# A change to a kernel

A Trainium2 kernel in raw Bass. Each change is traced through the code before it is run; then its result is given, and at the end why.

## The inputs

From the reference program:

~~~python
D_MODEL = 1024
BATCH = 1
SEQ = 512
DEPTH = 1
DEC_BATCH = 1
DEC_SEQ = 32
PAST_LEN = 128
CHUNK = 64
QBLOCK = 128
H_D = 4
DK_D = 64
DV_D = 128
H_R = 4
DK_R = 128
DV_R = 128
MIX_WIDTH = H_D * DV_D + H_R * DV_R
IN_COLS = 2 * H_D * 2 * DK_D + H_D * DV_D + 2 * H_R * DK_R + 2 * H_R * DV_R
N_MEM = 256
H_X = 4
HD_X = D_MODEL // H_X
PEER_HEADS = 8
N_KEYS = 128
N_EXPERTS = N_KEYS * N_KEYS
PEER_TOPK = 16
D_KEY = 256
PEER_BLOCK = 256
EPS = 1e-6
kernel_name = 'hybrid_diffattn_retnet_peer_stream_step'
_drawn_inputs = setup_inputs
def setup_inputs(seed: int = 0) -> dict:
    key = jax.random.key(seed)
    ks = jax.random.split(key, 32)
    nrm = lambda k, shape, s: jax.random.normal(k, shape, jnp.float32) * s
    gain = lambda k, shape: 1.0 + 0.01 * jax.random.normal(k, shape, jnp.float32)
    return {
        'x_prompt': nrm(ks[0], (BATCH, SEQ, D_MODEL), 1.0),
        'x_sample': nrm(ks[1], (DEC_BATCH, DEC_SEQ, D_MODEL), 1.0),
        'mem_prompt': nrm(ks[2], (BATCH, N_MEM, D_MODEL), 1.0),
        'cache_da_k': nrm(ks[3], (DEPTH, DEC_BATCH, PAST_LEN, H_D, 2, DK_D), 1.0),
        'cache_da_v': nrm(ks[4], (DEPTH, DEC_BATCH, PAST_LEN, H_D, DV_D), 1.0),
        'state_ret': nrm(ks[5], (DEPTH, DEC_BATCH, H_R, DK_R, DV_R), 1.0),
        'cache_mem_k': nrm(ks[6], (DEPTH, DEC_BATCH, N_MEM, H_X, HD_X), 1.0),
        'cache_mem_v': nrm(ks[7], (DEPTH, DEC_BATCH, N_MEM, H_X, HD_X), 1.0),
        'g_mix': gain(ks[8], (DEPTH, D_MODEL)),
        'w_in': nrm(ks[9], (DEPTH, D_MODEL, IN_COLS), D_MODEL ** -0.5),
        'lam_q1': nrm(ks[10], (DEPTH, DK_D), 0.1),
        'lam_k1': nrm(ks[11], (DEPTH, DK_D), 0.1),
        'lam_q2': nrm(ks[12], (DEPTH, DK_D), 0.1),
        'lam_k2': nrm(ks[13], (DEPTH, DK_D), 0.1),
        'g_da': gain(ks[14], (DEPTH, H_D, DV_D)),
        'g_ret': gain(ks[15], (DEPTH, H_R, DV_R)),
        'w_out': nrm(ks[16], (DEPTH, MIX_WIDTH, D_MODEL), MIX_WIDTH ** -0.5),
        'g_cross': gain(ks[17], (DEPTH, D_MODEL)),
        'g_mem': gain(ks[18], (DEPTH, D_MODEL)),
        'w_xq': nrm(ks[19], (DEPTH, D_MODEL, D_MODEL), D_MODEL ** -0.5),
        'w_xk': nrm(ks[20], (DEPTH, D_MODEL, D_MODEL), D_MODEL ** -0.5),
        'w_xv': nrm(ks[21], (DEPTH, D_MODEL, D_MODEL), D_MODEL ** -0.5),
        'w_xo': nrm(ks[22], (DEPTH, D_MODEL, D_MODEL), D_MODEL ** -0.5),
        'g_ffn': gain(ks[23], (DEPTH, D_MODEL)),
        'w_pq': nrm(ks[24], (DEPTH, D_MODEL, PEER_HEADS * D_KEY), D_MODEL ** -0.5),
        'peer_k1': nrm(ks[25], (DEPTH, PEER_HEADS, N_KEYS, D_KEY // 2), (D_KEY // 2) ** -0.5),
        'peer_k2': nrm(ks[26], (DEPTH, PEER_HEADS, N_KEYS, D_KEY // 2), (D_KEY // 2) ** -0.5),
        'peer_u': nrm(ks[27], (DEPTH, N_EXPERTS, D_MODEL), D_MODEL ** -0.5),
        'peer_v': nrm(ks[28], (DEPTH, N_EXPERTS, D_MODEL), PEER_HEADS ** -0.5),
        'g_final': gain(ks[29], (D_MODEL,)),
    }
def setup_inputs(seed=0):
    import zlib
    import numpy as np
    out = dict(_drawn_inputs(seed))
    spreads = {}
    factors = {'g_mix': 2.877,
     'lam_q1': 5.719,
     'g_da': 19.953,
     'g_ret': 5.601,
     'g_cross': 8.0,
     'g_mem': 5.785,
     'g_ffn': 29.264,
     'g_final': 34.167,
     'cache_da_k': 7.273,
     'cache_da_v': 8.0}
    for name, (base, spread) in spreads.items():
        noise = np.random.default_rng([zlib.crc32(name.encode()), seed]).standard_normal(out[name].shape)
        drawn = base * np.exp(spread * noise) if base else spread * noise
        out[name] = __import__('jax').numpy.asarray(drawn.astype(out[name].dtype))
    for name, factor in factors.items():
        out[name] = (out[name] * factor).astype(out[name].dtype)
    return out
~~~

## The kernel

This version passes the check below. Parts that the changes do not touch are left out, as marked.

~~~python
from contextlib import ExitStack
import numpy as np
import concourse.bass as bass
from concourse import mybir
ALU = mybir.AluOpType
ACT = mybir.ActivationFunctionType
AX_X = mybir.AxisListType.X
F32 = mybir.dt.float32
F32R = mybir.dt.float32r
BF16 = mybir.dt.bfloat16
U32 = mybir.dt.uint32
P = 128
D = 1024
C = D // P
TP, TS = 512, 32
T = TP + TS
HT = T // 2
TILES = [(0, 128), (128, 128), (256, 128), (384, 128), (512, 32)]
NT = len(TILES)
HEADS = 4
DK = 64
PAST = 128
CHUNK = 64
MEM = 256
PH = 8
KEYS = 128
TOPK = 16
EPS = 1e-6
LAM_INIT = 0.8 - 0.6
NEG = -1e30
FLOOR = -3.0e38
SLOPE8, G_DA, G_RET, GAMMA_L, GAMMA_LS, TAIL, TAIL_S = range(7)
NPAR = 8
QD, KD, VD, QR, KR, VR, GR = range(7)
NB_IN = 7
MK, MV, XQ = 0, 2, 4
NB_X = 6
SLOTS = 7
(U_MK0, U_QR, U_KR, U_MK1, U_VR, U_VRT, U_GR, U_MV, U_KT, U_QD, U_KD, U_VD, U_VDT,
 TURN) = 0, 1, 3, 5, 6, 8, 10, 12, 14, 16, 18, 20, 22, 24
U_FIRST = 8
def block_number(i, b):
    return i * 7 + {QD: 0, KD: 1, VD: 2, KR: 3, QR: 4, VR: 5, GR: 6}[b]
HALF_SLOT = {QD: 0, KD: 1, VD: 0, KR: 1, QR: 0, VR: 0, GR: 1}
N_WO = 7 * HEADS
N_XQ = N_WO + C
N_XO = N_XQ + 2 * HEADS
FRONT = N_XO + C
S_QR, S_MK0, S_KR, S_MK1, S_VR, S_GR, S_MV0 = range(7)
S_MV1, S_QD, S_KD, S_VD = range(4)
RAW_SLOT = {QD: S_QD, KD: S_KD, VD: S_VD, QR: S_QR, KR: S_KR, VR: S_VR, GR: S_GR}
XO_SLOT = [4, 5, 2, 3, 0, 1, 2, 3]
XO_TURN = [HEADS + 5, HEADS + 5] + [2 * HEADS + 3] * 4 + [2 * HEADS + 4] * 2
PQ_TURN = [2 * HEADS + 4, 2 * HEADS + 4, 2 * HEADS + 5, 2 * HEADS + 5]
GROUP = 4
TOK8 = 8
CTOK = GROUP * TOK8
NCHUNK = T // CTOK
U2_GROUPS = NCHUNK
U3_GROUPS = 2
U1_GROUPS = KEYS // GROUP - U2_GROUPS - U3_GROUPS
NPQ = 2 * PH
class Plan:
    def __init__(self, nc, start):
        self.nc, self.end, self.start_of = nc, start, {}
    def place(self, name, shape, dt=F32):
        at = -(-self.end // 32) * 32
        self.start_of[name] = at
        self.end = at + (2 if dt == BF16 else 4) * int(np.prod(shape[1:]))
        return self.nc.alloc_sbuf_tensor_at(name, shape, dt, offset=at)
class Steps:
    def __init__(self, eng, sem):
        self.eng, self.sem, self.here = eng, sem, 0
    def restart(self):
        self.eng.sem_clear(self.sem)
        self.here = 0
    def link(self, ins):
        ins.then_inc(self.sem, 1)
        self.here += 1
        self.eng.wait_ge(self.sem, self.here)
def encoder_step(nc, d):
    with ExitStack() as whole:
        def sem(name):
            return whole.enter_context(nc.semaphore(name))
        plan = Plan(nc, nc.sbuf_base)
        xT = plan.place("xT", [P, C, T])
        sq = plan.place("sq", [P, 2, T])
# ... lines 88 to 97 left out
        lam = plan.place("lam", [P, 4])
        wring = plan.place("wring", [P, SLOTS, C, P])
        bank = [whole.enter_context(nc.psum_tensor(f"bank{b}", [P, 512], F32)) for b in range(8)]
        x_landed = [sem(f"x_landed{p}") for p in range(4)]
# ... lines 102 to 133 left out
        unit_done, unit_taken = sem("unit_done"), sem("unit_taken")
        hi_ready, lo_ready = sem("hi_ready"), sem("lo_ready")
        hc_ready, hhi_ready = sem("hc_ready"), sem("hhi_ready")
        pk_landed = [sem("pk_landed0"), sem("pk_landed1")]
# ... lines 138 to 143 left out
        mixed_high, mixed_low, last_low = sem("mixed_high"), sem("mixed_low"), sem("last_low")
        g_stored = [sem("g_stored0"), sem("g_stored1")]
        wf_ready, whi_ready = sem("wf_ready"), sem("whi_ready")
        ag_landed = [sem("ag_landed0"), sem("ag_landed1")]
# ... lines 148 to 150 left out
        us = [halves.place(n, [P, 2, C, P], F32R) for n in ("u_hi", "u_lo")]
        front = Plan(nc, halves.end)
        def fr(name, shape, dt=F32):
            return front.place(name, shape, dt)
# ... lines 155 to 165 left out
        S = fr("S", [P, 2, 2, TP])
# ... lines 167 to 178 left out
        E = fr("E", [P, 2, MEM])
# ... lines 180 to 218 left out
        vs = [[pl.place(f"v_{n}{p}", [P, GROUP, D], F32R) for n in ("hi", "lo")]
              for p, pl in ((0, over_gates), (1, over_first))]
# ... lines 221 to 228 left out
        def half(h):
            return slice(h * HT, (h + 1) * HT)
        def tile_cols(t):
            return slice(TILES[t][0], TILES[t][0] + TILES[t][1])
        CONSTS = [(ident, "ident"), (ones, "ones"), (eps, "eps"), (gains, "gains"), (par, "par"),
                  (iota, "iota"), (lam_in, "lam"), (dist, "dist"), (decay, "decay"),
                  (cross_scale, "cross_scale")]
        NCONST = 16 * (len(CONSTS) + 1)
        NORM_MIX, NORM_MEM, NORM_CROSS, NORM_FFN, NORM_FINAL = range(5)
        MIXED_EARLY = [c for c in range(C) if c % HEADS < HEADS - 1]
        MIXED_LAST = [HEADS - 1, 2 * HEADS - 1]
        CROSS_EARLY, CROSS_LAST = list(range(2 * (HEADS - 1))), [2 * HEADS - 2, 2 * HEADS - 1]
        def made(i, u):
            return i * TURN + (U_FIRST + u + 1)
        def room(i, u):
            return i * TURN + (U_FIRST + u + 1)
        def in_sbuf(i, u):
            return i * TURN + (U_FIRST + u + 3)
        def results_stored(eng):
            eng.wait_ge(kd_stored, 16 + 16 * HEADS)
            eng.wait_ge(vd_stored, 32 + 32 * HEADS)
            eng.wait_ge(st_stored, 32 + 32 * HEADS)
            eng.wait_ge(mk_stored, 16 + 16 * HEADS)
            eng.wait_ge(mv_stored, 16 + 16 * HEADS)
        @block.sync
        def _(sp):
# ... lines 255 to 263 left out
            def weights(slot, src):
                sp.dma_start(wring[:, slot], src).then_inc(w_landed[slot], 16)
            def turn_weights(h, b, slot):
                weights(slot, d["w_in"][h, b])
# ... lines 268 to 274 left out
            def head_cache(h):
                sp.dma_start(ck[:], d["cache_k"][h]).then_inc(cache_landed, 16)
                sp.dma_start(cv[:], d["cache_v"][h]).then_inc(cache_landed, 16)
                sp.dma_start(st_in[:], d["state"][h]).then_inc(cache_landed, 16)
            head_cache(0)
            def after(s, n):
                sp.wait_ge(s, n)
                sp.sem_inc(passed, 1)
            def store_differential(h, keys, values):
                after(in_taken, keys)
                sp.dma_start(d["kd_out"][h], kdT[:]).then_inc(kd_stored, 16)
                after(in_taken, values)
                sp.dma_start(d["vd_out"][h], vd[:, 0:4]).then_inc(vd_stored, 16)
                sp.dma_start(d["vds_out"][h], vd[0:TS, 4]).then_inc(vd_stored, 16)
            def store_memory_keys(i):
                after(in_taken, in_sbuf(i, U_MK1))
                sp.dma_start(d["mk_out"][i], mkT[:]).then_inc(mk_stored, 16)
            def store_memory_values(i):
                after(in_taken, in_sbuf(i, U_MV + 1))
                sp.dma_start(d["mv_out"][i], mv[:]).then_inc(mv_stored, 16)
            def store_states(i):
                after(st_ready, i + 1)
                sp.dma_start(d["st_out"][i, 0], st[:, 3]).then_inc(st_stored, 16)
                sp.dma_start(d["st_out"][i, 1], st[:, 4]).then_inc(st_stored, 16)
            def split(n):
                after(lo_ready, n + 1)
# ... lines 301 to 349 left out
            def query_weights(h, b):
                weights(XQ + b, d["w_x"][h, XQ + b])
# ... lines 352 to 355 left out
            def memory_keys(h):
                sp.dma_start(mkT[:], d["mk_out"][h]).then_inc(mk_landed, 16)
            def cached_keys(h):
                sp.dma_start(cmk[:], d["cache_mem_k"][h]).then_inc(cmk_landed, 16)
            def memory_values(h):
                sp.dma_start(mv[:], d["mv_out"][h]).then_inc(mv_landed, 16)
            def cached_values(h):
                sp.dma_start(cmv[:], d["cache_mem_v"][h]).then_inc(cmv_landed, 16)
# ... lines 364 to 401 left out
            def load_keys(slot, src):
                sp.dma_start(pk[:, slot], src).then_inc(pk_landed[slot], 16)
# ... lines 404 to 408 left out
            with sp.Fori(0, PH // 2 - 1) as i:
                for j in range(2):
                    for s in range(2):
                        b = 2 * j + s
                        sp.wait_ge(lo_ready, i * 4 + (FRONT + b + 1))
                        weights(b, d["w_pq"][i + 1, b])
                    sp.wait_ge(sc_ready, i * 2 + j + 1)
                    load_keys(j, d["keys"][i + 1, j])
            for b in range(4):
                sp.wait_ge(lo_ready, FRONT + NPQ - 4 + b + 1)
                weights(b, d["u"][0, b])
            def first_group(g, table, nxt):
                for j in range(GROUP):
                    sp.wait_ge(lo_ready, g * GROUP + (FRONT + NPQ + j + 1))
                    weights(j, table[nxt, j])
                    sp.wait_ge(unit_taken, (g * GROUP + j) * 2 + (4 + 2 * NPQ + 2))
                    sp.dma_start(d["act"][g, j], actb[:, j]).then_inc(act_stored[j], 16)
            def chunk_gates(c, p):
                sp.wait_ge(g_taken, c * 8 + 10)
                sp.sem_inc(passed, 1)
                sp.dma_start(d["gates"][c].rearrange("p g k -> p (g k)"),
                             gst[:, p].rearrange("p k t -> p (k t)")).then_inc(g_stored[p], 16)
            with sp.Fori(0, U1_GROUPS) as i:
                first_group(i, d["u"], i + 1)
# ... lines 433 to 438 left out
            for j in range(GROUP):
                sp.wait_ge(lo_ready, FRONT + NPQ + KEYS - 2 * GROUP + j + 1)
                weights(j, d["u"][KEYS // GROUP - 1, j])
            def store_activations(g):
                for j in range(GROUP):
                    sp.wait_ge(unit_taken, 4 + 2 * (NPQ + g * GROUP + j + 1))
                    sp.dma_start(d["act"][g, j], actb[:, j]).then_inc(act_stored[j], 16)
            def load_group(g, p):
                sp.dma_start(aring[p][:], d["act"][g].rearrange("j p t -> p j t")).then_inc(ag_landed[p], 16)
                sp.dma_start(gring[p][:], d["gates"][:, :, g].rearrange("c p k -> p c k")).then_inc(ag_landed[p], 16)
            sp.wait_ge(g_stored[0], 16 + 16 * ((NCHUNK + 1) // 2))
            sp.wait_ge(g_stored[1], 16 + 16 * (NCHUNK // 2))
            for j in range(GROUP):
                sp.wait_ge(act_stored[j], 32)
            load_group(0, 0)
            store_activations(KEYS // GROUP - 2)
            for j in range(GROUP):
                sp.wait_ge(lo_ready, FRONT + NPQ + KEYS - GROUP + j + 1)
                weights(j, d["v"][0, j])
            store_activations(KEYS // GROUP - 1)
            for j in range(GROUP):
                sp.wait_ge(act_stored[j], 16 + 16 * (KEYS // GROUP))
            vb = FRONT + NPQ + KEYS
            def second_tiles(g, nxt):
                for j in range(GROUP):
                    sp.wait_ge(lo_ready, g * GROUP + (vb + j + 1))
                    sp.sem_inc(passed, 1)
                    weights(j, d["v"][nxt, j])
            def reload_group(used, g, p):
                sp.wait_ge(wf_ready, used * GROUP)
                sp.sem_inc(passed, 1)
                load_group(g, p)
            second_tiles(0, 1)
            sp.wait_ge(unit_done, 4 + 2 * (NPQ + KEYS))
            load_group(1, 1)
            reload_group(1, 2, 0)
# ... lines 475 to 489 left out
        def _(pool):
            def low(n, slot, dst, hi):
                pool.wait_ge(hi_ready, n + 1)
                pool.tensor_tensor(dst, wring[:, slot], hi.bitcast(F32), ALU.subtract).then_inc(lo_ready, 1)
            def low_block(n, raw, slot):
                low(n, raw, us[1][:, slot], us[0][:, slot])
            def low_odd(before):
                for c in range(1, C, 2):
                    pool.wait_ge(hhi_ready, C * before + c + 1)
                    pool.tensor_tensor(hs[1][:, c], mixedT[:, c], hs[0][:, c].bitcast(F32),
                                       ALU.subtract).then_inc(odd_ready, 1)
            def low_mixed(first, chunks):
                for k, c in enumerate(chunks):
                    pool.wait_ge(mixed_high, first + k + 1)
                    pool.tensor_tensor(hs[1][:, c], mixedT[:, c], hs[0][:, c].bitcast(F32),
                                       ALU.subtract).then_inc(mixed_low, 1)
            def of_head(i, b):
                low_block(block_number(i, b), RAW_SLOT[b], HALF_SLOT[b])
            for b in (QD, KD, VD, KR, QR):
                of_head(0, b)
                if b == QD:
                    low_odd(0)
            with pool.Fori(0, HEADS - 1) as i:
                of_head(i, VR)
                of_head(i, GR)
                for b in (QD, KD, VD, KR, QR):
                    of_head(i + 1, b)
            of_head(HEADS - 1, VR)
            of_head(HEADS - 1, GR)
            for b in range(C):
                low_block(N_WO + b, (b + 1) % 4, b % 2)
                if b == 1:
                    low_mixed(0, MIXED_EARLY)
            low_block(N_XQ, XQ, 0)
            low_odd(1)
            low_block(N_XQ + 1, XQ + 1, 1)
            with pool.Fori(0, HEADS) as i:
                for b in range(2):
                    low_block(i * 2 + (N_XQ + 2 + b), XQ + b, b)
            low_mixed(C, CROSS_EARLY)
            for b in range(2, C):
                low_block(N_XO + b, XO_SLOT[b], b % 2)
            for j in range(4):
                low_block(FRONT + j, j, j % 2)
                if j == 0:
                    low_odd(2)
            with pool.Fori(0, (NPQ + KEYS) // 4 - 1) as i:
                for j in range(4):
                    low_block(i * 4 + (FRONT + 4 + j), j, j % 2)
            for p in range(2):
                pool.wait_ge(g_stored[p], 16 + 16 * ((NCHUNK + 1 - p) // 2))
            with pool.Fori(0, KEYS // GROUP // 2) as i:
                for p in range(2):
                    for j in range(GROUP):
                        low(i * 8 + (FRONT + NPQ + KEYS + 4 * p + j), j,
                            vs[p][1][:, j].rearrange("p (c n) -> p c n", c=C),
                            vs[p][0][:, j].rearrange("p (c n) -> p c n", c=C))
        @block.tensor
        def _(pe):
            def norm_sums(k, n):
                pe.wait_ge(sq_used, C * (k + 1) + 2)
                if k:
                    pe.wait_ge(rms_ready, k)
                if n == T:
                    pe.matmul(bank[6][:, 0:HT], ones[:], sq_sum[:, 0:HT], start=True, stop=True)
                    m = pe.matmul(bank[7][:, 0:HT], ones[:], sq_sum[:, HT:T], start=True, stop=True)
                else:
                    m = pe.matmul(bank[6][:, 0:n], ones[:], sq_sum[:, 0:n], start=True, stop=True)
                m.then_inc(sums_ready, 1)
            pe.sem_inc(g_ready, 4)
            pe.sem_inc(y_ready, 32)
            pe.sem_inc(unit_done, 4)
            pe.wait_ge(const_landed, NCONST)
            norm_sums(NORM_MIX, T)
            def passes(out, whi, wlo, xhi, xlo, first, last):
                pe.matmul(out, whi, xhi, start=first, stop=False)
                pe.matmul(out, whi, xlo, start=False, stop=False)
                return pe.matmul(out, wlo, xhi, start=False, stop=last)
            def chunk_normed(k, before, c):
                if c % 2:
                    pe.wait_ge(odd_ready, C // 2 * before + (c + 1) // 2)
                else:
                    pe.wait_ge(h_ready, C * k + c + 2)
            def halves_ready(n):
                pe.wait_ge(hi_ready, n + 1)
                pe.wait_ge(lo_ready, n + 1)
            def product(out, slot, c, h, first, last):
                return passes(out, us[0][:, slot, c], us[1][:, slot, c], hs[0][:, c, half(h)],
                              hs[1][:, c, half(h)], first, last)
            def as_normed(outs, slot, k, before, done):
                for c in range(C):
                    chunk_normed(k, before, c)
                    for h in range(2):
                        m = product(outs[h][:, 0:HT], slot, c, h, c == 0, c == C - 1)
                        if c == C - 1:
                            m.then_inc(done, 1)
            def project(i, b, free, first=0):
                halves_ready(block_number(i, b))
                for h in range(2):
                    pe.wait_ge(in_taken, free + h)
                    for c in range(C):
                        m = product(bank[(first + h) % 2][:, 0:HT], HALF_SLOT[b], c, h, c == 0, c == C - 1)
                    m.then_inc(in_done, 1)
            def turn_values(taken, free):
                pe.wait_ge(in_taken, taken)
                pe.wait_ge(in_taken, free)
                for t in range(NT):
                    rows = TILES[t][1]
                    out = bank[0][:, t * P:(t + 1) * P] if t < 4 else bank[1][0:rows, 0:P]
                    m = pe.transpose(out, vT[:, tile_cols(t)], ident[:])
                m.then_inc(in_done, 2)
            def memory_keys(i, u, slot):
                pe.wait_ge(w_landed[slot], i * 32 + 32)
                pe.wait_ge(in_taken, room(i, u))
                for c in range(C):
                    m = pe.matmul(bank[u % 2][:, 0:MEM], wring[:, slot, c], memn[:, c], start=c == 0, stop=c == C - 1)
                m.then_inc(in_done, 1)
            def memory_values(i, b, slot, turn):
                pe.wait_ge(w_landed[slot], turn)
                pe.wait_ge(in_taken, room(i, U_MV + b))
                for mt in range(2):
                    for c in range(C):
                        m = pe.matmul(bank[b][:, mt * P:(mt + 1) * P], memn[:, c, mt * P:(mt + 1) * P],
                                      wring[:, slot, c], start=c == 0, stop=c == C - 1)
                m.then_inc(in_done, 1)
            def scores(i, t):
# ... lines 616 to 645 left out
            def values(i, t):
                rows = TILES[t][1]
                pe.wait_ge(at_taken, i * NT + t + 2)
                pe.wait_ge(pv_taken, i * NT + t + 1)
                o = bank[5 + t % 2][:, 0:rows]
                if t < 4:
                    for k in range(t + 1):
                        m = pe.matmul(o, vd[:, k], aT[:, k * P:(k + 1) * P], start=k == 0, stop=k == t)
                else:
                    pe.matmul(o, cv[:], aT[:, 0:rows], start=True, stop=False)
                    m = pe.matmul(o, vd[0:TS, 4], aT[0:TS, P:P + rows], start=False, stop=True)
                m.then_inc(pv_ready, 1)
            def sums(src, ready_sem, value, done):
                pe.wait_ge(ready_sem, value)
                pe.matmul(bank[6][:, 0:HT], ones[:], src[:, 0:HT], start=True, stop=True)
                pe.matmul(bank[7][:, 0:HT], ones[:], src[:, HT:T], start=True, stop=True).then_inc(done, 1)
# ... lines 662 to 742 left out
            def output_unit(n, taken, done, b, slot, h, chunks, last_ready):
                halves_ready(b + n)
                pe.wait_ge(taken, b * 2 + (h + 1))
                for c in chunks:
                    if c in last_ready:
                        pe.wait_ge(last_low, last_ready[c])
                    m = product(bank[h][:, 0:HT], slot, c, h, c == 0, c == C - 1)
                if C - 1 in chunks:
                    m.then_inc(done, 1)
            def output_projection(n, taken, done, begun, last_ready):
                for b in range(2):
                    for h in range(2):
                        chunks = [c for c in range(C) if b or c not in begun]
                        output_unit(n, taken, done, b, b, h, chunks, last_ready)
                with pe.Fori(0, C // 2 - 1) as i:
                    for slot in range(2):
                        for h in range(2):
                            output_unit(n, taken, done, i * 2 + (2 + slot), slot, h, range(C), {})
            MIXED_READY = {c: k + 1 for k, c in enumerate(MIXED_LAST)}
            CROSS_READY = {c: k + 3 for k, c in enumerate(CROSS_LAST)}
            def begin_output(h):
                pe.wait_ge(mixed_low, len(MIXED_EARLY))
                output_unit(N_WO, wo_taken, wo_done, 0, 0, h, MIXED_EARLY, {})
# ... lines 766 to 770 left out
            def query_unit(turn, k):
                b, h = k // 2, k % 2
                halves_ready(N_XQ + (turn * 2 + b))
                pe.wait_ge(x_taken, turn * 4 + (k + 1))
                for c in range(C):
                    m = product(bank[h][:, 0:HT], b, c, h, c == 0, c == C - 1)
                m.then_inc(x_done, 1)
            def begin_cross_output(h):
                pe.wait_ge(mixed_low, len(MIXED_EARLY) + len(CROSS_EARLY))
                output_unit(N_XO, xo_taken, xo_done, 0, 0, h, CROSS_EARLY, {})
# ... lines 781 to 794 left out
                def xturn(t):
                    rows = TILES[t][1]
                    pe.wait_ge(xp_ready, i * NT + t + 1)
                    pe.wait_ge(xt_taken, i * NT + t + 1)
                    if t == 4:
                        pe.sem_inc(passed, 1)
                    for k in range(2):
                        m = pe.transpose(bank[4][:, k * P:k * P + rows], E[0:rows, t % 2, k * P:(k + 1) * P],
                                         ident[0:rows, 0:rows])
                    m.then_inc(xt_ready, 1)
# ... lines 805 to 820 left out
                def next_queries(k):
                    if not last:
                        query_unit(i + 1, k)
                    elif k >= 2:
                        begin_cross_output(k - 2)
# ... lines 826 to 851 left out
            def unit(n, j, h):
                pe.wait_ge(unit_taken, n * 2 + (h + 1))
                out = bank[(2 * j + h) % 4][:, 0:HT]
                if h == 0:
                    halves_ready(n + FRONT)
                for c in range(C):
                    m = product(out, j % 2, c, h, c == 0, c == C - 1)
                m.then_inc(unit_done, 1)
# ... lines 860 to 878 left out
            def first_products(g, j):
                for h in range(2):
                    unit(g * GROUP + (NPQ + j), j, h)
# ... lines 882 to 894 left out
            def gate_products(c, j):
                pe.wait_ge(hot_ready, (c * GROUP) + j + 1)
                for b in range(2):
                    pe.wait_ge(g_taken, (c * GROUP + j) * 2 + (b + 1))
                    for k in range(4):
                        for q in range(3):
                            m = pe.matmul(bank[4 + b][:, k * P:(k + 1) * P], hot2[:, j % 2, 4 * b + k],
                                          gated[:, j % 2, q, 4 * b + k], start=q == 0, stop=q == 2)
                    m.then_inc(g_ready, 1)
# ... lines 904 to 907 left out
            with pe.Fori(0, U3_GROUPS) as i:
                for j in range(GROUP):
                    first_products(i + (KEYS // GROUP - U3_GROUPS), j)
            pe.wait_ge(unit_taken, 4 + 2 * (NPQ + KEYS))
            pe.wait_ge(g_taken, 2 + 2 * GROUP * NCHUNK)
            with pe.Fori(0, KEYS // GROUP // 2) as i:
                for p in range(2):
                    pe.wait_ge(lo_ready, i * 8 + (FRONT + NPQ + KEYS + 4 * (p + 1)))
                    pe.wait_ge(w_ready, (i * 2 + p + 2) * GROUP)
                    for n in range(2 * C):
# ... lines 918 to 927 left out
        def _(act):
            def squares(chunk, src, n, parity):
                act.wait_ge(sq_used, chunk + 1)
                act.activation(sq[:, parity, 0:n], src, ACT.Square).then_inc(sq_ready, 1)
            def roots(k, n):
                if k:
                    act.wait_ge(h_ready, C * k)
                act.wait_ge(sums_ready, k + 1)
                a = None
                for h in range(2 if n == T else 1):
                    w = min(n, HT)
                    a = act.activation(rms[:, h * HT:h * HT + w], bank[6 + h][:, 0:w], ACT.Sqrt, scale=1.0 / D,
                                       bias=eps[:, 0:1])
                a.then_inc(rms_ready, 1)
            def split_high(slot, landed, dst_slot):
                act.wait_ge(w_landed[slot], landed)
                act.activation(us[0][:, dst_slot], wring[:, slot], ACT.Copy).then_inc(hi_ready, 1)
            LOADS = {QD: (32, 16), KD: (32, 16), VD: (32, 16), QR: (32, 16), KR: (32, 32),
                     VR: (16, 16), GR: (16, 16)}
            def high_of_head(i, b):
                per_head, first = LOADS[b]
                split_high(RAW_SLOT[b], i * per_head + first, HALF_SLOT[b])
            def high_halves(k):
                for c in range(C):
                    act.wait_ge(hc_ready, C * k + c + 1)
                    act.activation(hs[0][:, c], mixedT[:, c], ACT.Copy).then_inc(hhi_ready, 1)
            def high_mixed(c):
                act.activation(hs[0][:, c], mixedT[:, c], ACT.Copy).then_inc(mixed_high, 1)
            def output_highs(k, taken, done, blocks):
                act.activation(table, eps[:, 0:1], ACT.Sqrt)
                for m in range(C):
                    if blocks[m] is not None:
                        act.wait_ge(done, 2 * (m + 1))
                        split_high(*blocks[m], m % 2)
                    act.wait_ge(taken, 2 * m + 4)
                    squares(C * k + m, xT[:, m], T, m % 2)
                roots(k, T)
# ... lines 965 to 980 left out
            act.activation(lam[:, 2:4], lam[:, 0:2], ACT.Exp).then_inc(lam_ready, 1)
            def unit(n, dst, src, fn=ACT.Copy, scale=1.0):
                act.wait_ge(in_done, n)
                act.activation(dst, src, fn, scale=scale).then_inc(in_taken, 1)
            def unit_T(n, dst, fn=ACT.Copy, scale=1.0, first=0):
                for h in range(2):
                    unit(n + h, dst[:, half(h)], bank[(first + h) % 2][:, 0:HT], fn, scale)
            def unit_rows(n, dst):
                unit(n, dst[:, 0:4].rearrange("p t n -> p (t n)"), bank[0][:])
                unit(n + 1, dst[0:TS, 4], bank[1][0:TS, 0:P])
            def mixer_turn(i, last):
                def exps(t):
                    rows = TILES[t][1]
                    keys = (t + 1) * P if t < 4 else PAST + TS
                    act.wait_ge(max_ready, i * NT + (t + 1))
                    for m in range(2):
                        s = S[0:rows, t % 2, m, 0:keys]
                        a = act.activation(s, s, ACT.Exp, scale=DK ** -0.5, bias=nmx[0:rows, t % 2, m:m + 1],
                                           accum_out=rs[0:rows, t % 2, m:m + 1])
                    a.then_inc(e_ready, 1)
                def turned(t):
                    rows = TILES[t][1]
                    act.wait_ge(at_ready, i * NT + (t + 1))
                    if t < 4:
                        a = act.activation(aT[:, 0:(t + 1) * P], bank[4][:, 0:(t + 1) * P], ACT.Copy)
                    else:
                        act.activation(aT[:, 0:rows], bank[4][:, 0:rows], ACT.Copy)
                        a = act.activation(aT[0:TS, P:P + rows], bank[4][0:TS, P:P + rows], ACT.Copy)
                    a.then_inc(at_taken, 1)
# ... lines 1010 to 1036 left out
                def memory_values(b):
                    unit(made(i, U_MV + b), mv[:, :, b * P:(b + 1) * P],
                         bank[b][:, 0:MEM].rearrange("p (m n) -> p m n", m=2))
# ... lines 1040 to 1114 left out
            def query_unit(turn, k):
                b, h = k // 2, k % 2
                act.wait_ge(x_done, turn * 4 + (k + 1))
                act.activation(xq_next[b][:, half(h)], bank[h][:, 0:HT], ACT.Copy).then_inc(x_taken, 1)
            def block_after(turn, b):
                split_high(XQ + b, turn * 16 + 16 * (HEADS + 2), b)
            def cross_head(i, last):
                def xexp(t):
                    rows = TILES[t][1]
                    act.wait_ge(xmax_ready, i * NT + (t + 1))
                    act.activation(E[0:rows, t % 2], bank[2 + t % 2][0:rows, 0:MEM], ACT.Exp,
                                   scale=(D // HEADS) ** -0.5, bias=xn[0:rows, t % 2:t % 2 + 1],
                                   accum_out=xr[0:rows, t % 2:t % 2 + 1]).then_inc(xe_ready, 1)
                def xturned(t):
                    rows = TILES[t][1]
                    act.wait_ge(xt_ready, i * NT + (t + 1))
                    act.activation(eT[:].rearrange("p (k n) -> p k n", k=2)[:, :, 0:rows],
                                   bank[4][:, 0:2 * P].rearrange("p (k n) -> p k n", k=2)[:, :, 0:rows],
                                   ACT.Copy).then_inc(xt_taken, 1)
                def next_queries(k):
                    if not last:
                        query_unit(i + 1, k)
                    elif k < 3:
                        for c in CROSS_EARLY[2 * k:2 * k + 2]:
                            high_mixed(c)
# ... lines 1140 to 1162 left out
            output_highs(NORM_FFN, xo_taken, xo_done, blocks + [(0, 16 * PQ_TURN[0]), None])
            def high(n, slot, landed, dst):
                act.wait_ge(w_landed[slot], landed)
                act.wait_ge(unit_done, n * 2 + 2)
                act.activation(dst, wring[:, slot], ACT.Copy).then_inc(hi_ready, 1)
            high_halves(2)
            with act.Fori(0, PH // 2) as i:
                for j in range(2):
                    for s in range(2):
                        b = 2 * j + s
                        high(i * 4 + (b + 1), (b + 1) % 4, i * 16 + 16 * (PQ_TURN[(b + 1) % 4] + (b == 3)), us[0][:, (b + 1) % 2])
                        for h in range(2):
                            act.wait_ge(unit_done, i * 8 + (4 + 2 * b + h + 1))
# ... lines 1176 to 1181 left out
                    act.activation(mine[0:TS, :, 4], bank[6][0:TS, 0:2 * P].rearrange("p (s n) -> p s n", s=2),
                                   ACT.Copy).then_inc(sc_taken, 1)
            def next_high(g, j):
                high(g * GROUP + (NPQ + j + 1), (j + 1) % 4, g * 16 + 16 * (PQ_TURN[(j + 1) % 4] + NPQ // 4 + (j == 3)),
                     us[0][:, (j + 1) % 2])
            def gelu(g, j):
                for h in range(2):
                    act.wait_ge(unit_done, (g * GROUP + (NPQ + j)) * 2 + (4 + h + 1))
                    if h == 0:
                        act.wait_ge(act_stored[j], (g + 1) * 16)
                    act.activation(actb[:, j, half(h)], bank[(2 * j + h) % 4][:, 0:HT],
                                   ACT.Gelu).then_inc(unit_taken, 1)
            def activations(g, j):
                next_high(g, j)
                gelu(g, j)
            with act.Fori(0, U1_GROUPS - 2) as i:
                for j in range(GROUP):
                    activations(i, j)
# ... lines 1200 to 1202 left out
            for j in range(GROUP):
                activations(U1_GROUPS - 2, j)
            act.wait_ge(selT_ready, 1)
            for t in range(NT):
# ... lines 1207 to 1211 left out
            for j in range(GROUP):
                activations(U1_GROUPS - 1, j)
            def gate_chunk(c, p, turn):
                for j in range(GROUP):
                    activations(c + U1_GROUPS, j)
                    for b in range(2):
                        act.wait_ge(g_ready, 4 + (c * GROUP + j) * 2 + (b + 1))
                        if j == 0 and b == 0:
                            act.wait_ge(g_stored[p], turn)
                        t0 = j * TOK8 + 4 * b
                        act.activation(gst[:, p, :, t0:t0 + 4].rearrange("p k t -> p t k"),
                                       bank[4 + b][:].rearrange("p (t k) -> p t k", t=4),
                                       ACT.Copy).then_inc(g_taken, 1)
            with act.Fori(0, NCHUNK // 2) as i:
                for p in range(2):
                    gate_chunk(i * 2 + p, p, (i + 1) * 16)
            gate_chunk(NCHUNK - 1, 0, (NCHUNK // 2 + 1) * 16)
            def v_high(g, p, j):
                act.wait_ge(w_landed[j], g * 16 + 16 * (PQ_TURN[j] + NPQ // 4 + KEYS // GROUP))
                if j == 0:
                    act.wait_ge(y_ready, g * 16 + 16)
                act.activation(vs[p][0][:, j].rearrange("p (c n) -> p c n", c=C), wring[:, j],
                               ACT.Copy).then_inc(hi_ready, 1)
            def w_high(g, p, j):
                act.wait_ge(wf_ready, g * GROUP + (j + 1))
                act.activation(wbs[p][0][:, j], wf[:, j % 2], ACT.Copy).then_inc(whi_ready, 1)
            def second_group(g, p):
                for j in range(GROUP):
                    v_high(g, p, j)
                for j in range(GROUP):
                    w_high(g, p, j)
            for j in range(GROUP):
                activations(KEYS // GROUP - 2, j)
            g = KEYS // GROUP - 1
            activations(g, 0)
            activations(g, 1)
            for k in range(GROUP):
                w_high(0, 0, k)
            next_high(g, 2)
            for k in range(3):
                v_high(0, 0, k)
            gelu(g, 2)
            v_high(0, 0, 3)
            gelu(g, 3)
            with act.Fori(0, KEYS // GROUP // 2 - 1) as i:
                second_group(i * 2 + 1, 1)
                second_group(i * 2 + 2, 0)
            second_group(KEYS // GROUP - 1, 1)
            act.activation(table, eps[:, 0:1], ACT.Sqrt)
            for c in range(C):
                act.wait_ge(y_taken, 8 + 2 * C * (KEYS // GROUP - 1) + 2 * (c + 1))
                squares(C * NORM_FINAL + c, xT[:, c], T, c % 2)
            roots(NORM_FINAL, T)
        @block.vector
        def _(dve):
            step = Steps(dve, vec)
            def add_squares(chunk, n, parity):
                dve.wait_ge(sq_ready, chunk + 1)
                dve.tensor_tensor(sq_sum[:, 0:n], sq_sum[:, 0:n], sq[:, parity, 0:n], ALU.add).then_inc(sq_used, 1)
                dve.wait_ge(sq_used, chunk + 3)
            def no_squares():
                step.link(dve.memset(sq_sum[:], 0))
            def normed(k, src, dst, n):
                dve.wait_ge(rms_ready, k + 1)
                step.link(dve.reciprocal(rms[:, 0:n], rms[:, 0:n]))
                for c in range(C):
                    dve.scalar_tensor_tensor(out=dst[:, c], in0=src[:, c], scalar=gains[:, k, c:c + 1],
                                             in1=rms[:, 0:n], op0=ALU.mult, op1=ALU.mult).then_inc(h_ready, 1)
                if k != NORM_FINAL:
                    no_squares()
            def normed_halves(k, before):
                dve.wait_ge(rms_ready, k + 1)
                step.link(dve.reciprocal(rms[:], rms[:]))
                def low_half(c):
                    dve.wait_ge(hhi_ready, C * before + c + 1)
                    dve.tensor_tensor(hs[1][:, c], mixedT[:, c], hs[0][:, c].bitcast(F32),
                                      ALU.subtract).then_inc(h_ready, 2)
                for c in range(C):
                    if c >= 2 and c % 2 == 0:
# ... lines 1291 to 1295 left out
            def low_last(c, high):
                dve.wait_ge(mixed_high, high)
                dve.tensor_tensor(hs[1][:, c], mixedT[:, c], hs[0][:, c].bitcast(F32),
                                  ALU.subtract).then_inc(last_low, 1)
            for s, n in ((s_taken, 1), (pv_taken, 2), (mixed_ready, 2), (wo_taken, 2), (xo_taken, 2),
                         (xpv_taken, 2), (y_taken, 8), (w_ready, GROUP)):
# ... lines 1302 to 1314 left out
            dve.wait_ge(lam_ready, 2)
            step.link(dve.tensor_tensor(lam[:, 0:1], lam[:, 3:4], lam[:, 2:3], ALU.subtract))
            step.link(dve.tensor_scalar(lam[:, 0:1], lam[:, 0:1], -LAM_INIT, None, ALU.add))
            dve.wait_ge(mem_landed, 16)
# ... lines 1319 to 1339 left out
                def combined(t):
                    rows = TILES[t][1]
                    keys = (t + 1) * P if t < 4 else PAST + TS
                    dve.wait_ge(e_ready, i * NT + (t + 1))
                    r = ri[0:rows, t % 2]
                    step.link(dve.reciprocal(r, rs[0:rows, t % 2]))
                    step.link(dve.tensor_scalar(r[:, 1:2], r[:, 1:2], lam[0:rows, 0:1], None, ALU.mult))
                    s0, s1 = S[0:rows, t % 2, 0, 0:keys], S[0:rows, t % 2, 1, 0:keys]
                    step.link(dve.tensor_scalar(s0, s0, r[:, 0:1], None, ALU.mult))
                    dve.scalar_tensor_tensor(out=s0, in0=s1, scalar=r[:, 1:2], in1=s0, op0=ALU.mult,
                                             op1=ALU.add).then_inc(a_ready, 1)
                def output(t):
                    rows = TILES[t][1]
                    dve.wait_ge(pv_ready, i * NT + (t + 1))
                    dve.tensor_copy(od[:, tile_cols(t)],
                                    bank[5 + t % 2][:, 0:rows]).then_inc(pv_taken, 1)
# ... lines 1356 to 1405 left out
            def residual(k, done, taken):
                with dve.Fori(0, 2) as i:
                    for b in range(4):
                        for h in range(2):
                            dve.wait_ge(done, i * 8 + (2 * b + h + 1))
                            x = xT[:, i * 4 + b, half(h)]
                            dve.tensor_tensor(x, bank[h][:, 0:HT], x, ALU.add).then_inc(taken, 1)
                        add_squares(i * 4 + (C * k + b), T, b % 2)
            residual(NORM_CROSS, wo_done, wo_taken)
            normed_halves(NORM_CROSS, 1)
            def queries(turn):
                dve.wait_ge(x_taken, turn * 4 + 4 + 2)
                dve.tensor_copy(xqT[:, 0], qrT[:])
                dve.tensor_copy(xqT[:, 1], krT[:]).then_inc(xq_ready, 1)
# ... lines 1420 to 1422 left out
                def xmax(t):
                    rows = TILES[t][1]
                    dve.wait_ge(xs_ready, i * NT + (t + 1))
                    step.link(dve.tensor_reduce(xm[0:rows, t % 2:t % 2 + 1], bank[2 + t % 2][0:rows, 0:MEM],
                                                AX_X, ALU.max))
                    dve.tensor_scalar(xn[0:rows, t % 2:t % 2 + 1], xm[0:rows, t % 2:t % 2 + 1],
                                      -(D // HEADS) ** -0.5, None, ALU.mult).then_inc(xmax_ready, 1)
                def xnorm(t):
                    rows = TILES[t][1]
                    dve.wait_ge(xe_ready, i * NT + (t + 2))
                    r = xr[0:rows, t % 2:t % 2 + 1]
                    step.link(dve.reciprocal(r, r))
                    dve.tensor_scalar(E[0:rows, t % 2], E[0:rows, t % 2], r, None, ALU.mult).then_inc(xp_ready, 1)
                def xoutput(t):
                    rows = TILES[t][1]
                    dve.wait_ge(xpv_ready, i * NT + (t + 1))
                    dve.tensor_scalar(mixedT[:, bass.ds(i * 2, 2), tile_cols(t)],
                                      bank[5 + t % 2][:, 0:2 * P].rearrange("p (b n) -> p b n", b=2)[:, :, 0:rows],
                                      1.0, None, ALU.mult).then_inc(xpv_taken, 1)
# ... lines 1442 to 1463 left out
            def top16(vals, idx, src, spare):
                step.link(dve.max(vals[:, 0:8], src))
                step.link(dve.max_index(idx[:, 0:8], vals[:, 0:8], src))
                step.link(dve.match_replace(spare, vals[:, 0:8], src, FLOOR))
                step.link(dve.max(vals[:, 8:16], spare))
                step.link(dve.max_index(idx[:, 8:16], vals[:, 8:16], spare))
# ... lines 1470 to 1494 left out
            with dve.Fori(0, NT) as i:
# ... lines 1496 to 1500 left out
                for s, key in ((0, key1), (1, key2)):
                    step.link(dve.tensor_tensor(hit[:], rankf[:, s][:, :, None].to_broadcast([P, PH * TOPK, TOPK]),
                                                iota[:, 0:TOPK][:, None, :].to_broadcast([P, PH * TOPK, TOPK]),
                                                ALU.is_equal))
                    h4 = hit[:].rearrange("p (h k) a -> p h k a", h=PH)
                    step.link(dve.tensor_tensor(h4, h4, key[:, i][:, :, None, :].to_broadcast([P, PH, TOPK, TOPK]),
                                                ALU.mult))
                    step.link(dve.tensor_reduce(sel[:, i, s], hit[:], AX_X, ALU.add))
                step.link(dve.tensor_tensor(dif[:], best[:, i],
                                            best[:, i, :, 0:1].to_broadcast([P, PH, TOPK]), ALU.subtract))
                step.link(dve.tensor_copy(best[:, i], dif[:]))
            dve.sem_inc(dif_ready, 1)
            dve.wait_ge(gexp_ready, 1)
            for t in range(NT):
                step.link(dve.tensor_reduce(gsum[:], best[:, t], AX_X, ALU.add))
                step.link(dve.reciprocal(gsum[:], gsum[:]))
                dve.tensor_tensor(sel[:, t, 2].rearrange("p (h k) -> p h k", h=PH), best[:, t],
                                  gsum[:][:, :, None].to_broadcast([P, PH, TOPK]), ALU.mult).then_inc(sel_ready, 1)
                dve.wait_ge(sel_ready, t + 1)
            dve.wait_ge(selT_taken, 1)
            for q in range(3):
                step.link(dve.tensor_copy(pieces[:, q], selT[:, 2]))
                if q < 2:
                    step.link(dve.tensor_tensor(selT[:, 2], selT[:, 2], pieces[:, q], ALU.subtract))
            with dve.Fori(0, NCHUNK) as i:
                step.restart()
                for j in range(GROUP):
                    dve.wait_ge(g_ready, (i * GROUP + j) * 2 + 2)
                    tok = bass.ds(i * CTOK + j * TOK8, TOK8)
                    def spread(k):
                        return selT[:, k, tok][:, :, None].to_broadcast([P, TOK8, KEYS])
                    every = iota[:][:, None, :].to_broadcast([P, TOK8, KEYS])
                    step.link(dve.tensor_tensor(hot1[:, j % 2], every, spread(0), ALU.is_equal))
                    dve.tensor_tensor(hot2[:, j % 2], every, spread(1), ALU.is_equal)
                    for q in range(3):
                        a = dve.tensor_tensor(gated[:, j % 2, q], hot1[:, j % 2],
                                              pieces[:, q, tok][:, :, None].to_broadcast([P, TOK8, KEYS]), ALU.mult)
                    a.then_inc(hot_ready, 1)
            def weighted(g, p, turn):
                def low_half(j):
                    dve.wait_ge(whi_ready, g * GROUP + (j + 1))
                    dve.tensor_tensor(wbs[p][1][:, j], wf[:, j % 2], wbs[p][0][:, j].bitcast(F32),
                                      ALU.subtract).then_inc(w_ready, 1)
                dve.wait_ge(ag_landed[p], turn)
                dve.wait_ge(y_ready, g * 16 + 16)
                for j in range(GROUP):
                    if j >= 2:
                        low_half(j - 2)
                        dve.wait_ge(w_ready, g * GROUP + (GROUP + j - 1))
                    elif j == 0:
                        dve.wait_ge(w_ready, g * GROUP + 4)
                    dve.tensor_tensor(wf[:, j % 2].rearrange("p (c t) -> p c t", c=NCHUNK),
                                      aring[p][:, j].rearrange("p (c t) -> p c t", c=NCHUNK),
                                      gring[p][:, :, j * CTOK:(j + 1) * CTOK], ALU.mult).then_inc(wf_ready, 1)
                low_half(GROUP - 2)
                low_half(GROUP - 1)
            def add_products(g, units=range(2 * C), last=False):
                for n in units:
                    b, h = n // 2, n % 2
                    dve.wait_ge(y_ready, g * 16 + (32 + n + 1))
                    dve.tensor_tensor(xT[:, b, half(h)], bank[n % 8][:, 0:HT], xT[:, b, half(h)],
                                      ALU.add).then_inc(y_taken, 1)
                    if last and h == 1:
                        add_squares(C * NORM_FINAL + b, T, b % 2)
            pairs = KEYS // GROUP // 2
            weighted(0, 0, 32)
            add_products(0, range(8))
            weighted(1, 1, 32)
            add_products(0, range(8, 2 * C))
            with dve.Fori(0, pairs - 1) as i:
                weighted(i * 2 + 2, 0, (i + 2) * 32)
                add_products(i * 2 + 1)
                weighted(i * 2 + 3, 1, (i + 2) * 32)
                add_products(i * 2 + 2)
            add_products(2 * pairs - 1, last=True)
            dve.wait_ge(y_taken, 8 + 16 * 2 * pairs)
            normed(NORM_FINAL, xT, yT, T)
def kernel(**inputs):
    import concourse.bacc as _bacc
    from concourse.bass_utils import run_bass_kernel_spmd as _run
    a = {k: np.asarray(v) for k, v in inputs.items()}
    def chunked(w):
        k, n = w.shape
        return w.reshape(k // P, P, n // P, P).transpose(2, 1, 0, 3)
    def features(x):
        return x.T.reshape(-1, P, x.shape[0]).transpose(1, 0, 2)
# ... lines 1587 to 1641 left out
    for name, v in host.items():
        arrays["in_" + name] = np.ascontiguousarray(v, dtype=np.float32)
        d[name] = nc.dram_tensor("in_" + name, arrays["in_" + name].shape, F32, kind="ExternalInput").ap()
    for name, shape in outs.items():
        d[name] = nc.dram_tensor("out_" + name, shape, F32, kind="ExternalOutput").ap()
    for name, shape in scratch.items():
        d[name] = nc.dram_tensor("scratch_" + name, shape, F32, kind="Internal").ap()
# ... lines 1649 to 1660 left out
~~~

## The check

Each version is built for the chip and then run in the instruction-level simulator with its race detector on. The run must end, and the outputs must be finite and agree with the reference within bounds. A version can fail by a data race, a semaphore race, a deadlock, NaN or inf, wrong values, a read of memory that it has not written, or a refusal by the build. The simulator fills memory that was never written with NaN and refuses most reads of bytes that still belong to an earlier tile. The race detector takes semaphore waits and drains, with what follows from them, as order. Queue order serves between TensorE's matmuls and transposes, except in the row-tile case below; on another engine it does not order a compute instruction's write after an earlier compute instruction's read, whatever the distance. It also counts as data races, when nothing orders them, two engines on one PSUM bank and 32-partition quadrant, reads included; two matmuls from different row tiles of one tiling mode into one bank and quadrant; and two Pool instructions in which different Q7 cores both read or both write the same 16 partitions, the cores being counted from each operand's start partition. A wait on an engine's compute instruction covers its earlier compute instructions. Most reads of SBUF or PSUM bytes last written under another tensor's name are refused, padding included.

## Change 1, to the kernel above

~~~diff
--- before.py
+++ after.py
@@ -60,6 +60,7 @@
 U3_GROUPS = 2
 U1_GROUPS = KEYS // GROUP - U2_GROUPS - U3_GROUPS
 NPQ = 2 * PH
+POOL_TILES = U1_GROUPS * GROUP
 class Plan:
     def __init__(self, nc, start):
         self.nc, self.end, self.start_of = nc, start, {}
@@ -533,17 +534,9 @@
                 low_block(FRONT + j, j, j % 2)
                 if j == 0:
                     low_odd(2)
-            with pool.Fori(0, (NPQ + KEYS) // 4 - 1) as i:
+            with pool.Fori(0, (NPQ + POOL_TILES) // 4 - 1) as i:
                 for j in range(4):
                     low_block(i * 4 + (FRONT + 4 + j), j, j % 2)
-            for p in range(2):
-                pool.wait_ge(g_stored[p], 16 + 16 * ((NCHUNK + 1 - p) // 2))
-            with pool.Fori(0, KEYS // GROUP // 2) as i:
-                for p in range(2):
-                    for j in range(GROUP):
-                        low(i * 8 + (FRONT + NPQ + KEYS + 4 * p + j), j,
-                            vs[p][1][:, j].rearrange("p (c n) -> p c n", c=C),
-                            vs[p][0][:, j].rearrange("p (c n) -> p c n", c=C))
         @block.tensor
         def _(pe):
             def norm_sums(k, n):
@@ -1522,10 +1515,15 @@
                 step.link(dve.tensor_copy(pieces[:, q], selT[:, 2]))
                 if q < 2:
                     step.link(dve.tensor_tensor(selT[:, 2], selT[:, 2], pieces[:, q], ALU.subtract))
+            def low(n, slot, dst, hi):
+                dve.wait_ge(hi_ready, n + 1)
+                dve.tensor_tensor(dst, wring[:, slot], hi.bitcast(F32), ALU.subtract).then_inc(lo_ready, 1)
+            dve.wait_ge(lo_ready, FRONT + NPQ + POOL_TILES)
             with dve.Fori(0, NCHUNK) as i:
                 step.restart()
                 for j in range(GROUP):
                     dve.wait_ge(g_ready, (i * GROUP + j) * 2 + 2)
+                    low(i * GROUP + (FRONT + NPQ + POOL_TILES + j), j, us[1][:, j % 2], us[0][:, j % 2])
                     tok = bass.ds(i * CTOK + j * TOK8, TOK8)
                     def spread(k):
                         return selT[:, k, tok][:, :, None].to_broadcast([P, TOK8, KEYS])
@@ -1536,6 +1534,8 @@
                         a = dve.tensor_tensor(gated[:, j % 2, q], hot1[:, j % 2],
                                               pieces[:, q, tok][:, :, None].to_broadcast([P, TOK8, KEYS]), ALU.mult)
                     a.then_inc(hot_ready, 1)
+            for n in range(KEYS - U3_GROUPS * GROUP, KEYS):
+                low(FRONT + NPQ + n, n % GROUP, us[1][:, n % 2], us[0][:, n % 2])
             def weighted(g, p, turn):
                 def low_half(j):
                     dve.wait_ge(whi_ready, g * GROUP + (j + 1))
@@ -1554,6 +1554,9 @@
                                       gring[p][:, :, j * CTOK:(j + 1) * CTOK], ALU.mult).then_inc(wf_ready, 1)
                 low_half(GROUP - 2)
                 low_half(GROUP - 1)
+                for j in range(GROUP):
+                    low(g * GROUP + (FRONT + NPQ + KEYS + j), j, vs[p][1][:, j].rearrange("p (c n) -> p c n", c=C),
+                        vs[p][0][:, j].rearrange("p (c n) -> p c n", c=C))
             def add_products(g, units=range(2 * C), last=False):
                 for n in units:
                     b, h = n // 2, n % 2
~~~

### Trace

1. The hunks in order.
   - Constants: `POOL_TILES = U1_GROUPS * GROUP`. NCHUNK = 544/32 = 17, so U2_GROUPS = 17, U3_GROUPS = 2, U1_GROUPS = 32-19 = 13 and POOL_TILES = 52.
   - Pool: the `low_block` loop shrinks to (16+52)/4-1 = 16 trips. The two `g_stored` waits and the loop writing `vs[p][1]` go.
   - Vector, before the chunk loop: a `low` function and a wait on `lo_ready`.
   - Vector, inside the chunk loop: one `low` per (i, j), which reads `wring[:, j]` and `us[0]`, writes `us[1][:, j % 2]`, waits on `hi_ready` and increments `lo_ready`.
   - Vector, after that loop: eight `low` calls, for n = 120..127.
   - Vector, in `weighted`: four `low` calls writing `vs[p][1]`.

2. Tile coverage, counted from FRONT. Pool does 0..3 in its unchanged lines, then `i * 4 + (FRONT + 4 + j)`: trip 0 gives 4..7, trip 8 gives 36..39 and trip 15 gives 64..67. The Vector chunk loop gives `i * GROUP + 68 + j`: trip 0 is 68..71, trip 8 is 100..103 and trip 16 is 132..135. The tail gives 16+120..16+127 = 136..143. `weighted(g)` starts at 144 + 4g, so g = 0 gives 144..147 and g = 31 gives 268..271. There is no gap or overlap. The slots `j`, `n % GROUP` and the parities `j % 2`, `n % 2` agree with tile mod 4 and tile mod 2, because 68 and 16 are multiples of 4.

3. Can `lo_ready` be met by increments of two engines in either order? Pool's last increment brings it to FRONT+68. Vector issues its first only after `dve.wait_ge(lo_ready, FRONT + NPQ + POOL_TILES)`, the same FRONT+68. That wait closes the question, and no Pool increment of `lo_ready` remains afterwards.

4. Can that wait itself hang? Pool tile 67 needs `hi_ready` at FRONT+68. ScalarE makes it in `activations(12, 2)`, where 12*4+16+2+1 = 67. Before it stands `act.wait_ge(selT_ready, 1)`, and Vector has already passed `selT_taken` when it reaches the new wait. The printed Tensor `unit` needs only halves and `unit_taken`, neither of them from the blocked Vector position. It closes.

5. Overwriting `us[1]` while TensorE reads it. `high(n)` has `act.wait_ge(unit_done, n * 2 + 2)`. With the initial 4, that value means tile n-2, the earlier user of the same half slot, is finished. `low` waits for that `high` through `hi_ready`, so the order is carried along. `wring[:, slot]` is reloaded by `sp` after `lo_ready`, which is incremented by the Vector instruction itself. The operands are legal: two SBUF inputs and an SBUF output over all 128 partitions from partition 0, and Vector already writes F32R halves in `low_half`.

6. Chunk loop, first trips. At (0,0) Vector waits `g_ready >= 2`, met by the initial 4. Tile 68's high is made in `activations(12, 3)`, before `gate_chunk(0, ...)`. At (0,1) tile 69's high comes from `next_high(13, 0)`, the first action of chunk 0, needing `unit_done` 140, so tile 67. That is Pool's tile, already done. At (0,2) Vector waits `g_ready >= 6`, the gate products of (0,0), whose `hot_ready` was issued after tile 68's low. Tile 70's high follows ScalarE's gelu of tile 68 and gate copies of (0,0). The Tensor loop here is left out. With each tile's products ahead of that tile's gate products, no cycle appears. At trip 16, j = 3, tile 135's high comes from `next_high(29, 2)` and the same pattern holds.

7. The tail, n = 120..127. Tile 136's high is made by `next_high(29, 3)` in the last `gate_chunk`. Tiles 137..140 come from `activations(KEYS // GROUP - 2, j)`: 30*4+16+j+1. Then, with g = 31, `activations(g, 0)` makes 141 and `activations(g, 1)` makes 142. At that point `hi_ready` is FRONT+143. Where is tile 143 made? It is `next_high(g, 2)`: 124+16+3 = 143.

8. What stands before it on ScalarE:
   `for k in range(GROUP): w_high(0, 0, k)`
   and only after that `next_high(g, 2)`. Each `w_high` begins `act.wait_ge(wf_ready, g * GROUP + (j + 1))`, so with group 0 it waits for 1, 2, 3 and 4. It increments `whi_ready`, not `hi_ready`.

9. Who increments `wf_ready`? The multiply in Vector's `weighted`, `.then_inc(wf_ready, 1)`. The first call is `weighted(0, 0, 32)`, which in the new program order stands after the whole tail loop. The last tail call is `low(FRONT + 143, 3, ...)` with `dve.wait_ge(hi_ready, FRONT + 144)`.

10. Could `wf_ready` begin above zero? The printed initial increments on Vector name `w_ready`, not `wf_ready`, and those on TensorE name `g_ready`, `y_ready` and `unit_done`. The uses count from zero: `w_high` of group 0 waits for 1 and then reads `wf[:, 0]`, and `reload_group(1, 2, 0)` waits for 4 before refilling the ring that group 0 used. So 1 means that the first multiply is done.

11. The cycle is therefore: Vector at tile 143 needs `hi_ready` FRONT+144; ScalarE, whose instruction stream is in order, stands at `w_high(0, 0, 0)` needing `wf_ready` 1; that comes only from Vector's later `weighted(0, 0, 32)`. In the earlier version Pool did tile 143's low, so Vector reached `weighted` without it. The Trainium skill's architecture page says engines have their own instruction streams and synchronise only through semaphores, so nothing else can release either side. TensorE also stops, at `halves_ready(FRONT + 143)`.

12. Does anything fail before this? The chunk loop's new accesses were closed in steps 3 to 6. Tail tiles 136..142 get their highs from ScalarE instructions preceding `w_high`. Their gelus need only TensorE products of tiles whose lows Vector has issued, and tile 142's low needs only `next_high(31, 1)`. So Vector does arrive at tile 143.

13. The remaining place, `weighted`. The removed `g_stored` waits protected the over-gates halves. SP waits for both `g_stored` counts before `load_group(0, 0)`, and `weighted` waits `ag_landed[p]`, so order would be carried. For g = 1, `v_high(1, 1, 0)` waits `y_ready` 32, met by the initial 32. At g = 2 it needs 48, which group 0's products give. No second fault shows, though the run does not get that far.

14. Forecast: the cycle of step 11 depends on program order alone, so it occurs on every schedule, at the last first-table tile. No earlier race or refusal is visible in the printed lines. The expected result is a hang, with Vector waiting on `hi_ready` and ScalarE on `wf_ready`.

Verdict before the run: it deadlocks (chance of passing: 3 in 100).

### Result

The version deadlocked.

~~~text
DeadlockException: Deadlock detected!
simulate(): machine quiescent with 10 timeline(s) still parked — deadlock:
  Core 0: ACT waits for DVE, DVE waits for ACT.
  The program has branches, so an instruction said to be still to come may never run.
  Core 0: ACT is stuck at I-6784 (Activation, kernel.py:1230): wf_ready (Sem200) is 0 and must be >= 1. DVE I-8530 (TensorTensor, kernel.py:1552) would add 1, but comes 2 instructions after I-8526, where DVE is stuck; 15 more instructions would add to it.
  Core 0: DVE is stuck at I-8526 (TensorTensor, kernel.py:1520): hi_ready (Sem173) is 195 and must be >= 196. ACT I-6793 (Activation, kernel.py:1160) would add 1, but comes 5 instructions after I-6784, where ACT is stuck; 16 more instructions would add to it.
  Core 0: PE is stuck at I-4863 (EventSemaphore, just before kernel.py:558): hi_ready (Sem173) is 195 and must be >= 196. ACT I-6793 (Activation, kernel.py:1160) would add 1, but comes 5 instructions after I-6784, where ACT is stuck; 16 more instructions would add to it.
  Core 0: SP is stuck at I-951 (DMACopy, kernel.py:266): lo_ready (Sem174) is 195 and must be >= 196. DVE
~~~

## Trying a fix

Step 11 found this cycle. FRONT is 52, so the message's 196 is FRONT + 144: DVE and PE lack tile 143's `hi_ready`, while ACT stands at `wf_ready` 1. A repair must issue `next_high(g, 2)` before `w_high(0, 0, k)`, leaving all Vector lows in place.

~~~diff
--- before.py
+++ after.py
@@ -1239,7 +1239,7 @@
             activations(g, 0)
             activations(g, 1)
+            next_high(g, 2)
             for k in range(GROUP):
                 w_high(0, 0, k)
-            next_high(g, 2)
             for k in range(3):
                 v_high(0, 0, k)
~~~

`next_high(31, 2)` needs slot 3's last first-table load, which follows tile 139's low, and `unit_done` 288, which means tile 141 is finished; `activations(g, 1)` already waits for that. Vector then reaches `weighted(0, 0, 32)`, whose `wf_ready` frees `w_high`. The second-table lows come after the multiplies, and `v_high` carries the reuse of `vs`. The remaining risk is a second wait cycle or a race in that loop, where SP's lines are left out. Chance of passing: 87 in 100.

The patched version passed the check.

The run confirms that the reordering removes the cycle and that the second-table lows behind it pass the check; the patched version was not run on a chip. The patch cures the fault. It gives up only the old order on ScalarE, where `w_high(0, 0, k)` preceded the last first-table high. The words "must issue" hold only while the Vector lows keep their places: taking tile 143's low after the multiplies of `weighted(0, 0, 32)` and before its second-table lows would also break this cycle (not run).

## Why change 1 failed

The deciding rule comes from the code and the architecture page of the Trainium skill: each engine runs its own instruction stream, and only semaphores release a waiting one. Before the change, Pool's separate stream held the wait for the last first-table high, so Vector went on to the multiplies that release ScalarE. By that rule a chip would hang too (not run).

The trace in hindsight. The forecast was right, and for the right cause. Steps 7 to 11 decided it. One clause of step 12 is too narrow: a `gelu` does not need only TensorE products, since for h = 0 it also has `act.wait_ge(act_stored[j], (g + 1) * 16)`, which SP's activation stores raise. The run got past those waits, so the forecast stands.

The printed `wf_ready` of 0 bears out step 10, which inferred the start value with some lines left out. Vector's arrival at the last tail instruction bears out the progress that steps 4 and 6 expected across left-out selection and Tensor code. Step 13 lies beyond the hang; the patched version ran those accesses and passed.

To carry over. When work moves from one engine to another, check each moved wait against the new engine's later instructions: if its producer first waits for one of those, directly or through other engines, the engines in that cycle stop for good.
